# A change to a kernel

A Trainium2 kernel in Tile. Each change is traced through the code before it is run; then its result is given, and at the end why.

## The inputs

From the reference program:

~~~python
D_MODEL = 1024
BATCH = 1
SEQ = 256
DEPTH = 2
CHUNK = 64
Q_BLOCK = 128
NORM_EPS = 1e-6
DA_HEADS = 4
DA_DK = 64
DA_DV = 2 * DA_DK
HG_HEADS = 4
HG_DK = 128
HG_DV = 128
ML_HEADS = 4
ML_DK = 128
ML_DV = 128
ML_CONV = 4
N_BRANCH = 3
BRANCH_W = 512
D_FF = 2816
N_EXPERTS = 8
TOP_K = 2
N_DENSE = (DEPTH + 1) // 2
N_MOE = DEPTH // 2
A_QK = DA_HEADS * DA_DK
COLS = (('a_q1', A_QK), ('a_q2', A_QK), ('a_k1', A_QK), ('a_k2', A_QK),
        ('a_v', DA_HEADS * DA_DV),
        ('b_q', HG_HEADS * HG_DK), ('b_f', HG_HEADS * HG_DK),
        ('b_i', HG_HEADS * HG_DV), ('b_g', HG_HEADS * HG_DV),
        ('c_qk', 2 * ML_HEADS * ML_DK), ('c_v', ML_HEADS * ML_DV),
        ('c_o', ML_HEADS * ML_DV), ('c_i', ML_HEADS), ('c_f', ML_HEADS),
        ('gate', N_BRANCH * D_MODEL))
COL_NAMES = tuple(n for n, _ in COLS)
COL_OFFSETS = tuple(int(v) for v in np.cumsum([s for _, s in COLS])[:-1])
D_IN = sum(s for _, s in COLS)
HEAD_DIM = 64
BLOCK = 128
def setup_inputs(seed=0):
    out = dict(first_inputs(seed))
    for name, value in second_inputs(seed + 1).items():
        if name != "x":
            out[name + "_2"] = value
    return out
def setup_inputs(seed=0):
    import zlib
    import numpy as np
    out = dict(_drawn_inputs(seed))
    spreads = {}
    factors = {'norm1_w': 4.677,
     'norm2_w': 2.999,
     'c_conv_b': 6.889,
     'a_qnorm_w': 8.0,
     'a_knorm_w': 7.431,
     'a_lambda_q1': 4.753,
     'a_lambda_k1': 4.701,
     'a_lambda_q2': 5.926,
     'a_lambda_k2': 5.13,
     'a_subln_w': 8.0,
     'b_lb_logits': 3.675,
     'b_gnorm_w': 8.0,
     'c_igate_b': 64.0,
     'c_norm_w': 8.0,
     'moe_router_b': 6.972,
     'norm_g_2': 8.0,
     'fox_q_norm_2': 8.0,
     'fox_k_norm_2': 8.0,
     'dsw_q_norm_2': 8.0,
     'dsw_k_norm_2': 8.0}
    for name, (base, spread) in spreads.items():
        noise = np.random.default_rng([zlib.crc32(name.encode()), seed]).standard_normal(out[name].shape)
        drawn = base * np.exp(spread * noise) if base else spread * noise
        out[name] = __import__('jax').numpy.asarray(drawn.astype(out[name].dtype))
    for name, factor in factors.items():
        out[name] = (out[name] * factor).astype(out[name].dtype)
    return out
~~~

## The kernel

This version passes the check below. Parts that the changes do not touch are left out, as marked.

~~~python
import heapq
import itertools
import math
from contextlib import ExitStack, contextmanager
import numpy as np
import concourse.bass as bass
from concourse import mybir
F32 = mybir.dt.float32
F32R = mybir.dt.float32r
BF = mybir.dt.bfloat16
I32 = mybir.dt.int32
U32 = mybir.dt.uint32
# ... lines 13 to 17 left out
PSUM = bass.MemoryType.PSUM
D = 1024
FF = 2816
EPS = 1e-6
NEG, LARGE = -float(2.0 ** 100), 3e38
MODS = "sh1", "sc1", "g1", "sh2", "sc2", "g2"
TAGS = {
    "raw": (8192, 5), "wh": (4096, 4), "wl": (4096, 4), "hh": (8192, 1), "hl": (8192, 1), "macc": (4096, 1),
    "g": (4096, 2), "F4": (4096, 3), "M4": (4096, 2), "Y4": (4096, 4), "G4": (4096, 3),
    "P2": (2080, 7), "T2": (2080, 5), "E2": (2048, 6), "r": (256, 8), "sp": (64, 20), "sa": (64, 20),
}
BANKS = {"pa": 3, "pb": 4, "pt": 1}
FILLER, FIRST = -30000.0, 1e7
SWITCH, WAIT, URGENT, LOOK, RELEASE, TICK = 3000.0, 100.0, 20.0, 300.0, 1000.0, 10240 / 3
# ... lines 32 to 35 left out
class Op:
    __slots__ = ("eng", "fn", "tiles", "dur", "table", "preds", "succs", "left", "ready", "prio", "bytes", "cols", "bias", "wait", "at", "name", "fns")
ENGINES = {"tensor": "PE", "vector": "DVE", "scalar": "ACT", "gpsimd": "POOL", "sync": "SP"}
TABLE = {AF.Exp: "exp", AF.Tanh: "exp", AF.Ln: "ln", AF.Silu: "silu", AF.Sin: "sin"}
class Recorder:
    def __init__(s, tc):
        s.tc, s.nc = tc, tc.nc
        s.tag_of, s.order = {}, {}
        s.reset()
# ... lines 45 to 51 stand in the diff
        if t not in s.tag_of:
            return None
        if s.tag_of[t] in BANKS:
            return t, 0, 128, 0, 1
        size = mybir.dt.size(ap.dtype)
        p, f = divmod(ap.offset, step)
        ext = sum(abs(k) * (c - 1) for k, c in list(ap.ap)[1:]) + 1
# ... lines 59 to 65 stand in the diff
        op = Op()
        op.eng, op.bias, op.wait = ENGINES[engine], s.bias, s.wait
        op.fn = lambda: getattr(getattr(s.nc, engine), method)(*args, **kw)
        aps = [x for x in args[1:] if hasattr(x, "tensor")] + [
            x for k, x in kw.items() if hasattr(x, "tensor") and k != "accum_out"]
        outs = [args[0]] + ([kw["accum_out"]] if kw.get("accum_out") is not None else [])
        s.cost(op, method, args, kw, outs[0], aps)
        op.name = method, outs[0].tensor.name, [z.tensor.name for z in aps]
        rd = [r for r in map(s.region, aps) if r]
# ... lines 75 to 80 stand in the diff
            first.append(op)
        first = first[0] if first else None
        i = len(s.ops) - (first is not None and first is not op)
        preds = set()
        hit = lambda a, b: a[1] < b[2] and b[1] < a[2] and a[3] < b[4] and b[3] < a[4]
        for r in rd:
            ws, rs = s.hist.setdefault(r[0], ([], []))
            preds.update(j for q, j in ws if hit(q, r))
            if s.tag_of[r[0]] in BANKS:
                preds.update(j for q, j in rs if s.ops[j].eng != op.eng)
            rs.append((r, i))
        for r in wr:
            ws, rs = s.hist.setdefault(r[0], ([], []))
            preds.update(j for q, j in ws if hit(q, r))
            preds.update(j for q, j in rs if j != i and hit(q, r))
            inside = lambda q: r[1] <= q[1] and q[2] <= r[2] and r[3] <= q[3] and q[4] <= r[4]
            ws[:] = [z for z in ws if not inside(z[0])] + [(r, i)]
            rs[:] = [z for z in rs if z[1] == i or not inside(z[0])]
        if first is not None and first is not op:
            preds.discard(i)
# ... lines 101 to 107 stand in the diff
        op.preds = preds
        s.ops.append(op)
    def cost(s, op, method, args, kw, out, ins):
        op.table, op.bytes, op.cols = None, 0, 0
        n = int(np.prod(out.shape[1:]))
        if method == "dma_start":
            op.dur = {"SP": 60, "ACT": 650, "POOL": 1000}[op.eng]
            op.bytes = int(np.prod(out.shape)) * mybir.dt.size(out.dtype)
        elif op.eng == "PE":
# ... lines 117 to 123 left out
            op.dur = c / 2.4 + (14 if dt == F32R else 2)
            op.cols = c * ins[0].shape[0] / 128
        elif op.eng == "ACT":
            func = args[2]
            op.table = TABLE.get(func)
            psum = s.tag_of.get(ins[0].tensor.name) in BANKS
            extra = sum(hasattr(kw.get(k), "tensor") for k in ("bias", "scale", "accum_out"))
            op.dur = n / 1.2 + (51 if psum else 94) + 94 * extra
        elif op.eng == "DVE":
            if method == "tensor_reduce":
                n = int(np.prod(ins[0].shape[1:]))
            if method == "reciprocal":
                n *= 6
            fast = method in ("tensor_scalar", "tensor_copy", "memset") and all(
                z.dtype in (F32, F32R) and s.tag_of.get(z.tensor.name) not in BANKS for z in ins)
            pointers = sum(hasattr(z, "tensor") for z in args[2:]) if method == "tensor_scalar" else (
                hasattr(args[2], "tensor") if method == "scalar_tensor_tensor" else 0)
            op.dur = n / 0.96 * (0.5 if fast else 1.0) + 68 + 61 * pointers
        else:
            op.dur = 400 + 150 * n if ALU.pow in args else 270 + max(n - 8, 0) * 2
    def flush(s, hold=()):
        ops = s.ops
        N = len(ops)
        lat = lambda a, b: LATENCY[a.eng].get(b.eng, 200)
        for op in ops:
            op.succs, op.left, op.ready = [], len(op.preds), 0.0
        for i, op in enumerate(ops):
            for j in op.preds:
                ops[j].succs.append(i)
        uses, line, seen = {}, {}, {}
        for i, op in enumerate(ops):
            for t in op.tiles:
                uses[t] = uses.get(t, 0) + 1
                if t not in seen:
                    seen[t] = i
                    tag = s.tag_of[t]
                    if tag:
                        line.setdefault(tag, []).append(t)
        heir = {t: seen[u] for tag, q in line.items() for t, u in zip(q, q[TAGS[tag][1] if tag in TAGS else BANKS[tag]:])}
        rest = 0.0
        for i in range(N - 1, -1, -1):
            op = ops[i]
            tail = max((ops[j].prio + lat(op, ops[j]) for j in op.succs), default=0.0)
            for t in op.tiles:
                if heir.get(t, -1) > i:
                    tail = max(tail, ops[heir[t]].prio + RELEASE)
            op.prio = tail + op.dur + (2000 + op.bytes / 360 if op.bytes else 0)
            if op.eng == "PE":
                rest += op.dur
                op.prio = max(op.prio, rest)
        for op in ops:
            op.prio += op.bias
        pos = {t: k for q in line.values() for k, t in enumerate(q)}
        nxt = {tag: 0 for tag in line}
        free = {tag: (TAGS[tag][1] if tag in TAGS else BANKS[tag]) for tag in line}
        got = set()
        engines = ["PE", "DVE", "ACT", "POOL", "SP"]
        avail = {e: [] for e in engines}
        busy = {e: 0.0 for e in engines}
# ... lines 183 to 186 left out
        window, columns, full = TICK, 0.0, False
        def can(op):
            need = {}
            for t in op.tiles:
                if t not in got:
                    tag = s.tag_of[t]
                    if tag:
                        need.setdefault(tag, []).append(pos[t])
# ... lines 195 to 202 left out
        for i, op in enumerate(ops):
            if op.left == 0:
                avail[op.eng].append(i)
        push(0.0, "tick", None)
        while events:
            now = events[0][0]
            while events and events[0][0] <= now + 1e-9:
                _, _, kind, what = heapq.heappop(events)
                if kind == "done":
                    for t in ops[what].tiles:
# ... lines 213 to 216 left out
            while again:
                again = False
                for e in engines:
# ... lines 220 to 222 left out
                    for k, i in enumerate(avail[e]):
                        op = ops[i]
                        if op.ready > now + LOOK:
                            continue
                        v = op.prio - op.wait * max(0.0, op.ready - now)
                        if e == "ACT" and op.table and op.table != table:
                            v -= SWITCH
                        if (score is None or v > score) and can(op):
                            best, score = k, v
                    if best is None:
                        continue
                    i = avail[e][best]
                    op = ops[i]
# ... lines 236 to 248 left out
                        table = op.table
                    dur = op.dur
                    if e == "PE":
                        while now >= window:
                            full, columns, window = columns >= 3060, 0.0, window + TICK
                        columns += op.cols
                        if not full:
                            dur *= 2
                    busy[e] = start + dur
                    end = busy[e]
                    if op.bytes:
                        dma_free = max(dma_free, end + 1400) + op.bytes / 360
                        end = dma_free + 300
                    op.at = now
                    order.append(i)
                    push(busy[e], "tick", None)
                    push(end + 130, "done", i)
                    for j in op.succs:
                        q = ops[j]
                        q.left -= 1
                        q.ready = max(q.ready, end + lat(op, q))
                        if q.left == 0:
                            avail[q.eng].append(j)
# ... lines 272 to 276 left out
        with s.tc.manual_schedule():
            for i in order:
                ops[i].fn()
        s.reset()
class Queue:
    def __init__(s, rec, name):
        s.rec, s.name = rec, name
    def __getattr__(s, method):
        return lambda *args, **kw: s.rec.add(s.name, method, args, kw)
def mm3(nc, out, a, b, first, last):
    nc.tensor.matmul(out, a[0], b[0], start=first, stop=False)
    nc.tensor.matmul(out, a[0], b[1], start=False, stop=False)
    nc.tensor.matmul(out, a[1], b[0], start=False, stop=last)
def weave(*parts):
    at = [0] * len(parts)
    live = set(range(len(parts)))
    while live:
        i = min(live, key=lambda i: (at[i] + 0.5) / parts[i][1])
        at[i] += 1
        if next(parts[i][0], live) is live:
# ... lines 297 to 300 left out
class Net:
    def __init__(s, tc, A, out, tap=None):
        s.tc, s.A, s.out = tc, A, out
        s.nc = s.rec = Recorder(tc)
        s.tap = tap or (lambda *a: None)
        s.ctx = ExitStack()
        s.fill, s.filling = [], True
        s.wh, s.wl, s.raws = itertools.repeat("wh"), itertools.repeat("wl"), itertools.repeat("raw")
# ... lines 309 to 316 left out
        s.rec.tag_of[tile.tensor.name] = tag
        return tile
    def c(s, shape, dt=F32, name="c"):
        return s.note(s.cp.tile(shape, dt, name=s.nm(name)), None)
    def t(s, shape, tag, dt=F32):
        size, bufs = TAGS[tag]
        assert int(np.prod(shape[1:])) * mybir.dt.size(dt) <= size, (tag, shape)
        return s.note(s.wp.tile(shape, dt, name=s.nm(tag), tag=tag, bufs=bufs, padded_shape=None), tag)
    def ps(s, tag, shape=(128, 512), dt=F32):
        return s.note(s.pp.tile(list(shape), dt, name=s.nm(tag), tag=tag, bufs=BANKS[tag]), tag)
    def consts(s):
        nc = s.nc
        s.dmat = s.c([128, 256], name="dmat")
        nc.gpsimd.iota(s.dmat, pattern=[[1, 256]], base=0, channel_multiplier=-1,
                       allow_small_or_imprecise_dtypes=True)
        s.ident = s.c([128, 128], name="ident")
# ... lines 333 to 354 left out
        p = s.ps("pb")
# ... lines 356 to 359 left out
    def load_cond(s):
        nc, A = s.nc, s.A
        cc = s.rows([A["c"][0].rearrange("(a b) -> a b", b=128)], nc.scalar)
        th = s.c([128, 8])
        nc.scalar.activation(th, cc, AF.Tanh, scale=0.5)
# ... lines 365 to 386 left out
    def masks_mixer(s):
        nc = s.nc
        m0, m1 = s.t([128, 1024], "G4"), s.t([128, 1024], "G4")
        nc.bias = FIRST
        s.sel = m0[0:4, 512:1024].rearrange("p (h k) -> p h k", h=4)
        nc.gpsimd.iota(s.sel, pattern=[[1, 4], [0, 128]], base=0, channel_multiplier=-1,
                       allow_small_or_imprecise_dtypes=True)
        pj = s.t([128, 128], "T2", I32)
        jj = s.t([128, 128], "T2", I32)
        nc.gpsimd.iota(pj, pattern=[[0, 128]], base=0, channel_multiplier=1)
        nc.gpsimd.iota(jj, pattern=[[1, 128]], base=0, channel_multiplier=0)
        s.reset = m1[:, 512:1024]
        nc.gpsimd.iota(s.reset, pattern=[[0, 8], [1, 64]], base=0, channel_multiplier=0,
                       allow_small_or_imprecise_dtypes=True)
        nc.bias = -20000.0
# ... lines 402 to 430 left out
        nc.bias = 0.0
# ... lines 432 to 437 left out
    def evac_split(s, ps, hi, lo, scale=1.0):
        nc = s.nc
        nc.scalar.activation(hi, ps, AF.Copy, scale=scale)
        nc.vector.scalar_tensor_tensor(lo, ps, scale, hi.bitcast(F32), ALU.mult, ALU.subtract)
    def chunk(s, src, mode, tags=None):
        nc = s.nc
        KT, C = src.shape[0] // 128, src.shape[1]
        pieces = {}
        k1 = 0
        while k1 < KT:
            k0, tag = k1, next(s.raws)
            kt = min(TAGS[tag][0] // 2048, KT - k0)
            k1 = k0 + kt
            raw = s.t([128, kt, C], tag)
            nc.sync.dma_start(raw, src[k0 * 128:k1 * 128].rearrange("(k p) c -> p k c", p=128))
            for i in range(0, C if mode == "c" else kt, 256 if mode == "c" else 2):
                r = raw[:, :, i:i + 256] if mode == "c" else raw[:, i:i + 2]
                pieces[(k0 // 4, i // 256) if mode == "c" else (k0 + i) // 2] = [r, None]
        if s.filling:
            s.do_fill()
        def split(key):
            p = pieces[key]
            if p[1] is None:
                r = p[0]
                shape = [128, r.shape[1], r.shape[2]]
                h, l = next(tags) if tags else (next(s.wh), next(s.wl))
                hi, lo = s.t(shape, h, F32R), s.t(shape, l, F32R)
                nc.scalar.activation(hi, r, AF.Copy)
                nc.vector.tensor_tensor(lo, r, hi.bitcast(F32), ALU.subtract)
                p[1] = (hi, lo)
            return p[1]
        def get(k, c0, c1):
            if mode == "c":
                o = c0 // 256 * 256
# ... lines 472 to 477 stand in the diff
        raw = s.t([128, KT, C], "r")
        nc.gpsimd.dma_start(raw, src.rearrange("(k p) c -> p k c", p=128))
        hi, lo = s.t([128, KT, C], "r", F32R), s.t([128, KT, C], "r", F32R)
        nc.scalar.activation(hi, raw, AF.Copy)
        nc.vector.tensor_tensor(lo, raw, hi.bitcast(F32), ALU.subtract)
        return lambda k, c0, c1: (hi[:, k, c0:c1], lo[:, k, c0:c1])
    def do_fill(s, n=1):
        for _ in range(min(n, len(s.fill))):
            s.fill.pop(0)()
    def fm(s, W, x, j, out, KT=8):
        for k in range(KT):
            mm3(s.nc, out, W(k, j * 128, j * 128 + 128), x(k), k == 0, k == KT - 1)
    def tm(s, W, x, c0, c1, KT=8, apart=False, step=1):
        block = lambda z, b: z[:, b * 128:b * 128 + 128] if step == 1 else z.rearrange("p (m h) -> p h m", h=2)[:, b]
        out = [s.ps("pa") for _ in range(2)]
        for k, b in [(k, b) for b in range(2) for k in range(KT)] if apart else [(k, b) for k in range(KT) for b in range(2)]:
            a = tuple(block(z, b) for z in x(k))
            mm3(s.nc, out[b][:, 0:c1 - c0], a, W(k, c0, c1), k == 0, k == KT - 1)
        return out
    def mod_parts(s, l, part, tag="macc"):
        nc = s.nc
        st = {}
        def load(i):
            raw = s.t([128, 2, 1024], "raw")
            cols = slice(part * 1024, part * 1024 + 1024)
            src = s.A["w_mod"][l, i * 256:i * 256 + 256, cols].rearrange("(k p) c -> p k c", p=128)
            cond = [s.cond[:, i * 2 + k:i * 2 + k + 1] for k in range(2)]
            if i == 3:
                for k in range(2):
                    nc.sync.dma_start(raw[:, k], src[:, k])
            else:
                nc.sync.dma_start(raw, src)
# ... lines 510 to 512 left out
            for k in range(2):
                if i == 0 and k == 0:
                    nc.vector.tensor_scalar(acc, raw[:, k], cond[k], None, ALU.mult)
                else:
                    nc.vector.scalar_tensor_tensor(acc, raw[:, k], cond[k], acc, ALU.mult, ALU.add)
# ... lines 518 to 520 left out
    def mod_finish(s, l, part, acc):
        nc = s.nc
        if MODS[part][0] == "s":
            p = s.ps("pa")
# ... lines 525 to 530 left out
        else:
            g = s.t([128, 1024], "g")
            src = s.A["b_mod"][l, part * 1024:part * 1024 + 1024]
            nc.gpsimd.dma_start(g, bass.AP(tensor=src.tensor, offset=src.offset, ap=[[0, 128], [1, 1024]]))
            for n in range(2):
                p = s.ps("pa")
                sl = slice(n * 512, n * 512 + 512)
# ... lines 538 to 540 left out
    def norm(s, col, sc=None, sh=None):
# ... lines 542 to 547 left out
        hh, hl = s.t([128, 8, 256], "hh", F32R), s.t([128, 8, 256], "hl", F32R)
        for b in range(2):
            nc.wait = WAIT
            s.finish(b)
            nc.wait = URGENT
            xb, ss = s.x[b], s.t([128, 1], "sp")
# ... lines 554 to 558 left out
            k0 = 0
            for n in (1, 1, 2, 4):
                p = s.ps("pb", (128, n, 128))
# ... lines 562 to 570 left out
                hi, lo = (z[:, k0:k0 + n, b * 128:b * 128 + 128] for z in (hh, hl))
# ... lines 572 to 574 left out
        nc.wait = WAIT
        s.finish = lambda b: None
        s.hh, s.hl = hh, hl
# ... lines 578 to 585 left out
        on = s.t([128, 4, 128], "E2")
# ... lines 587 to 593 left out
        p = s.ps("pb", (128, 2, 256))
# ... lines 595 to 598 left out
    def mixer(s, l):
        nc, A = s.nc, s.A
        W = A["w_in"][l]
# ... lines 602 to 604 left out
        s.filling = False
# ... lines 606 to 611 left out
        q2, k2, b2 = [], [], []
        wq, wf = [], []
        def b_qf(hp):
            if not wq:
                wq.append(s.chunk(W[:, 1536:2048], "c"))
            p = s.ps("pa", (128, 2, 256))
            for e in range(2):
                s.fm(wq[0], x, 2 * hp + e, p[:, e])
            th = s.t([128, 512], "T2")
# ... lines 621 to 628 left out
            p = s.ps("pa", (128, 2, 256))
# ... lines 630 to 635 left out
        sg = s.t([128, 2, 512], "M4")
        def b_g():
            wg = s.chunk(W[:, 3072:3584], "k")
            for b, p in enumerate(s.tm(wg, x, 0, 512)):
                th = s.t([128, 512], "T2")
# ... lines 641 to 644 left out
        qkc, vc, qk, va, more = [], [], [], [], {}
        def c_qk():
            for ch in range(2):
                wc = s.chunk(W[:, 3584 + ch * 512:4096 + ch * 512], "c")
                for hp in range(2):
                    p = s.ps("pa", (128, 2, 256))
# ... lines 651 to 671 left out
        def a_qk():
            for ch in range(2):
# ... lines 674 to 676 left out
                for b, p in enumerate(s.tm(w, x, 0, 512)):
                    n = s.head_norm(p, 8)
                    pt = s.ps("pt", (128, 4, 128))
# ... lines 680 to 696 left out
        yb = pair()
        for _ in b_qf(0):
            pass
        weave((b_att(), 18), (seq(b_qf(1), b_g(), a_qk(), c_rows(), c_o(), c_qk(), c_v()), 17))
        s.filling = True
# ... lines 702 to 708 left out
        ya = pair()
# ... lines 710 to 712 left out
        for _ in s.merge(l, 0, ya, x, "last", m):
# ... lines 714 to 716 left out
    def out_proj(s, w, y, g):
# ... lines 718 to 720 left out
        wc = s.chunk(w[:, 512:1024], "k")
        def finish(b):
            p = s.ps("pa")
# ... lines 724 to 727 left out
    def out_early(s, w, y, early, st):
        for n in range(2):
            wc = s.chunk(w[:, n * 512:n * 512 + 512], "k")
            ps = [s.ps("pa"), s.ps("pa" if n == 0 else "pt")]
# ... lines 732 to 746 left out
    def add_x(s, p, g, b, n):
        nc = s.nc
        xs = s.x[b][:, n * 512:n * 512 + 512]
        if g is None:
            nc.vector.tensor_tensor(xs, p, xs, ALU.add)
        else:
            t = s.t([128, 512], "E2")
            nc.vector.tensor_tensor(t, p, g[:, n * 512:n * 512 + 512], ALU.mult)
            nc.vector.tensor_tensor(xs, t, xs, ALU.add)
# ... lines 756 to 758 left out
    def merge(s, l, i, y, x, place, out=None):
# ... lines 760 to 765 left out
                p = s.ps("pa", (128, 2, 256))
# ... lines 767 to 772 left out
                p = s.ps("pa", (128, 2, 256))
# ... lines 774 to 813 left out
        nc.scalar.activation(lf, u, AF.Ln, bias=1.0)
# ... lines 815 to 837 left out
            p = s.ps("pb", (128, 4, 128))
# ... lines 839 to 869 left out
        p = s.ps("pb", (128, 2, 128))
# ... lines 871 to 893 left out
        o = s.ps("pb", (128, 4, 128))
# ... lines 895 to 921 left out
        th = s.t([128, 512], "T2")
        nc.scalar.activation(th, a, AF.Tanh, scale=0.5)
# ... lines 924 to 929 left out
        nc.scalar.activation(u, u, AF.Ln, bias=1.0)
        nc.vector.scalar_tensor_tensor(r, z, 0.0, u, ALU.min, ALU.subtract)
    def c_rows(s, l, src, x):
        nc, A = s.nc, s.A
        raw = s.t([128, 8, 8], "r")
        nc.gpsimd.dma_start(raw, src.rearrange("(k p) c -> p k c", p=128))
        wide, w = s.t([128, 8, 128], "wl"), s.t([128, 8, 128], "wh", F32R)
# ... lines 937 to 943 left out
        p = s.ps("pa", (128, 256))
# ... lines 945 to 949 left out
        bias = s.gate_b[l]
# ... lines 951 to 964 left out
        pt = s.ps("pt", (128, 4, 4))
# ... lines 966 to 972 left out
    def c_heads(s, l, hp, q, k, rows, vc, so, yc):
        nc = s.nc
        M3, acol, em = rows
        nums = [s.ps("pb", (128, 2, 130)) for _ in range(2)]
# ... lines 977 to 979 left out
            pe = s.ps("pb", (128, 384))
# ... lines 981 to 985 left out
            pq = s.ps("pb", (128, 384))
# ... lines 987 to 1004 left out
        rec, r2 = s.t([128, 4], "sa"), s.t([128, 4], "sa")
# ... lines 1006 to 1010 left out
        on = s.t([128, 4, 128], "E2")
# ... lines 1012 to 1041 left out
    def a_lambda(s, l, lam_init):
# ... lines 1043 to 1046 left out
        pr, e = s.t([1, 2, 64], "T2"), s.t([1, 2], "sa")
# ... lines 1048 to 1053 left out
        p = s.ps("pt")
# ... lines 1055 to 1058 left out
    def a_heads(s, hp, qT, kT, va, neglam, sub, ya):
        nc = s.nc
        o = s.ps("pb", (128, 4, 128))
        for b in range(2):
            nk = 128 * (b + 1)
            ps = [s.ps("pb", (128, 2, 256)) for _ in range(2)]
            for e, p in enumerate(ps):
                bias = s.biasA[:, 2 * hp + e:2 * hp + e + 1, 256 - nk:256]
# ... lines 1067 to 1073 left out
            for e, p in enumerate(ps):
# ... lines 1075 to 1086 left out
                pt = s.ps("pb", (128, 256))
                for kb in range(b + 1):
                    nc.tensor.transpose(pt[:, kb * 128:kb * 128 + 128], a[:, kb * 128:kb * 128 + 128], s.ident)
                at = s.t([128, 256], "E2")
# ... lines 1091 to 1097 left out
    def ffn(s, then=None):
        nc, A = s.nc, s.A
        x = s.norm(s.norms[:, 16:24], s.mod[0, "sc2"], s.mod[0, "sh2"])
        w1, w3, w2 = A["ffn_w1"][0], A["ffn_w3"][0], A["ffn_w2"][0]
        y = [[s.ps("pb") for _ in range(2)] for _ in range(2)]
        narrow = FF - FF // 512 * 512
        cuts = [(0, 512), (512, narrow)] + [(c0, 512) for c0 in range(512 + narrow, FF, 512)]
        for c0, C in cuts:
            ng = C // 256
            gh, gl = s.t([128, 2 * ng, 256], "Y4", F32R), s.t([128, 2 * ng, 256], "Y4", F32R)
            if c0 == 0:
                wa = s.chunk(w1[:, 0:C], "k", iter((("M4", "M4"), ("Y4", "Y4"), ("wh", "wl"), ("wh", "wl"))))
                pa = s.tm(wa, x, 0, C, apart=True)
# ... lines 1111 to 1118 left out
                    p = s.ps("pt", (128, 4, 128))
# ... lines 1120 to 1122 left out
            else:
                wa = s.chunk(w1[:, c0:c0 + C], "c")
                sg = []
                for jp in range(ng):
                    p = s.ps("pa", (128, 2, 256))
# ... lines 1128 to 1133 left out
                for jp in range(ng):
                    p = s.ps("pa", (128, 2, 256))
# ... lines 1136 to 1139 left out
                    sl = slice(2 * jp, 2 * jp + 2)
# ... lines 1141 to 1157 left out
    def moe(s):
        nc, A = s.nc, s.A
        x = s.norm(s.norms[:, 24:32], s.mod[1, "sc2"], s.mod[1, "sh2"])
        raw, rw, rb = s.t([128, 8, 8], "r"), s.t([128, 8, 16], "E2", F32R), s.t([128, 8], "sa")
# ... lines 1162 to 1164 left out
        src = A["moe_router_b"][0]
        nc.gpsimd.dma_start(rb, bass.AP(tensor=src.tensor, offset=src.offset, ap=[[0, 128], [1, 8]]))
        iota8 = s.t([128, 8], "sa")
        nc.gpsimd.iota(iota8, pattern=[[1, 8]], base=0, channel_multiplier=0, allow_small_or_imprecise_dtypes=True)
        s.selb = s.c([128, 2, 8], BF, name="selb")
        s.self = s.c([128, 2, 8], name="self")
        s.comb = s.c([128, 2, 8], name="comb")
        for b in range(2):
            p = s.ps("pb")
            for k in range(8):
                hi, lo = (z[:, b * 128:b * 128 + 128] for z in x(k))
                for z, n in ((hi, 16), (lo, 8)) if k == 0 else ((lo, 8), (hi, 16)):
                    nc.tensor.matmul(p[:, 0:n], z, rw[:, k, 0:n], start=k == 0 and n == 16, stop=k == 7 and n == 16)
            lt = s.t([128, 8], "sa")
            nc.vector.tensor_tensor(lt, p[:, 0:8], rb, ALU.add)
            nc.vector.tensor_tensor(lt, lt, p[:, 8:16], ALU.add)
            mx, sm = s.t([128, 1], "sa"), s.t([128, 1], "sa")
            nc.vector.tensor_reduce(mx, lt, AX.X, ALU.max, negate=True)
            pr = s.t([128, 8], "sa")
            nc.scalar.activation(pr, lt, AF.Exp, bias=mx, accum_out=sm)
            nc.vector.reciprocal(sm, sm)
            nc.vector.tensor_scalar(pr, pr, sm, None, ALU.mult)
            top, ix, ixf = s.t([128, 8], "sa"), s.t([128, 8], "sa", U32), s.t([128, 2], "sa")
            nc.vector.max(top, pr)
            nc.vector.max_index(ix, top, pr)
# ... lines 1190 to 1192 left out
            w = s.t([128, 2], "sa")
            nc.vector.tensor_scalar(w, top[:, 0:2], sm, None, ALU.mult)
            oh = [s.t([128, 8], "sa") for _ in range(2)]
# ... lines 1196 to 1200 left out
            nc.vector.scalar_tensor_tensor(s.comb[:, b], oh[1], w[:, 1:2], oh[0], ALU.mult, ALU.add)
        tri = s.t([128, 128], "T2", BF)
        nc.vector.tensor_scalar(tri, s.dmat[:, :128], 0.0, None, ALU.is_gt)
        one = s.t([128, 128], "T2", BF)
        nc.vector.memset(one, 1.0)
        p = s.ps("pt")
        nc.tensor.matmul(p[:, 0:8], tri, s.selb[:, 0], start=True, stop=True)
        nc.tensor.matmul(p[:, 8:16], one, s.selb[:, 0], start=True, stop=False)
        nc.tensor.matmul(p[:, 8:16], tri, s.selb[:, 1], start=False, stop=True)
        nc.tensor.matmul(p[:, 16:24], one, s.selb[:, 0], start=True, stop=False)
        nc.tensor.matmul(p[:, 16:24], one, s.selb[:, 1], start=False, stop=True)
        s.pos = s.c([128, 2, 8], name="pos")
        nc.vector.tensor_copy(s.pos, p[:, 0:16].rearrange("p (b e) -> p b e", b=2))
# ... lines 1214 to 1221 stand in the diff
                for k4 in range(0, 8, 4):
                    p = s.ps("pa", (128, 512))
                    for k in range(4):
# ... lines 1225 to 1247 stand in the diff
                        if base:
                            q = s.t([128, 1], "sa")
                            nc.vector.tensor_scalar(q, pos, float(base), None, ALU.subtract)
# ... lines 1251 to 1335 stand in the diff
        for jp in range(2):
            p = s.ps("pa", (128, 2, 256))
            for e in range(2):
                s.fm(wc, x, 2 * jp + e, p[:, e])
            th = s.t([128, 2, 256], "T2")
            nc.scalar.activation(th, p, AF.Tanh, scale=0.5)
            nc.vector.scalar_tensor_tensor(out[:, 2 * jp:2 * jp + 2], th, 1.0, p, ALU.add, ALU.mult)
            yield
    def fox_setup(s):
# ... lines 1345 to 1354 left out
    def fox(s):
        nc, A = s.nc, s.A
        W = A["fox_w_in_2"][0]
# ... lines 1358 to 1361 left out
        def proj(hf, T, v):
            for i in range(2):
                w = s.chunk(W[:, i * 1024 + hf * 512:i * 1024 + hf * 512 + 512], "k")
                t = s.t([128, 4, 256], (("F4", "F4"), ("macc", "g"))[hf][i])
                for b, p in enumerate(s.tm(w, x, 0, 512, apart=hf + i == 0)):
                    n = s.head_norm(p, 8)
                    pt = s.ps("pt", (128, 4, 128))
                    for j in range(4):
                        nc.tensor.transpose(pt[:, j], n[:, 2 * j:2 * j + 2].rearrange("p h d -> p (h d)"), s.ident)
                    nc.scalar.activation(t[:, :, b * 128:b * 128 + 128], pt, AF.Copy, scale=(qs, ks)[i])
                T.append(t)
                yield
            w = s.chunk(W[:, 2048 + hf * 512:2560 + hf * 512], "k")
            for b, p in enumerate(s.tm(w, x, 0, 512)):
# ... lines 1376 to 1381 left out
        for _ in proj(0, T[0], v[0]):
# ... lines 1383 to 1389 left out
        p = s.ps("pa")
# ... lines 1391 to 1412 left out
        nc.gpsimd.iota(pid, pattern=[[-1, 16]], base=0, channel_multiplier=1, allow_small_or_imprecise_dtypes=True)
# ... lines 1414 to 1419 left out
                o = s.ps("pb", (128, 2, 2, 65))
                ps = [s.ps("pb", (128, 384)) for _ in range(2)]
# ... lines 1422 to 1444 left out
        sg = [s.t([128, 4, 256], "G4") for _ in range(2)]
        zs = [[s.t([128, 4, 256], "Y4", F32R) for _ in range(2)] for _ in range(2)]
        for _ in s.gates(W[:, 3072:3584], x, sg[0]):
# ... lines 1448 to 1450 left out
        for _ in attend(1, T[1], v[1]):
            pass
        nc.bias = FILLER
        for _ in s.out_early(A["fox_w_out_2"][0], y, 4, st):
            pass
        nc.bias = 0.0
# ... lines 1457 to 1461 left out
    def flip(s, ex, n):
        nc = s.nc
        pt = s.ps("pb", (128, n, 128))
# ... lines 1465 to 1471 left out
        r, on = s.t([128, 2, 2], "sa"), s.t([128, 2, 2, 64], "E2")
        nc.vector.reciprocal(r, o[:, :, :, 64])
        nc.vector.tensor_tensor(on, o[:, :, :, 0:64], r[:, :, :, None].to_broadcast([128, 2, 2, 64]), ALU.mult)
        p = s.ps("pb", (128, 256))
# ... lines 1476 to 1516 left out
    def dsw_setup(s):
# ... lines 1518 to 1520 left out
        for i, n in enumerate(("q", "k")):
            src = A[f"dsw_{n}_norm_2"][0, :, 0:16]
# ... lines 1523 to 1536 left out
        nc.gpsimd.iota(pid, pattern=[[0, 1]], base=0, channel_multiplier=1, allow_small_or_imprecise_dtypes=True)
# ... lines 1538 to 1560 left out
    def dsw(s):
        nc, A = s.nc, s.A
        W = A["dsw_w_in_2"][0]
        x = s.norm(s.norms[:, 40:48])
        parity = lambda z: z.rearrange("p j (h m) -> p j m h", h=2)
        def proj(qt, T, V):
            for g in range(3):
                t = s.t([128, 4, 256], (("F4", "F4", "M4"), ("F4", "macc", "M4"))[qt % 2][g])
                for i in range(2):
                    w = s.chunk(W[:, (3 * i + g) * 1024 + qt * 256:(3 * i + g) * 1024 + qt * 256 + 256], "c")
                    for b, p in enumerate(s.tm(w, x, 0, 256, apart=qt + g == 0)):
                        n = s.head_norm(p, 4)
                        tb, tc = s.rc[:, 3 * i + g, b], s.rs[:, 3 * i + g, b]
# ... lines 1574 to 1579 left out
                        pt = s.ps("pt", (128, 2, 128))
# ... lines 1581 to 1583 left out
                        if i == 0 or g > 0:
                            to, pt = parity(to)[:, :, b * 64:b * 64 + 64], pt.rearrange("p j (m h) -> p j m h", h=2)
# ... lines 1586 to 1597 left out
        def attend(qt, T, V):
            z = zs[qt]
            for pr in range(2):
                o = s.ps("pb", (128, 2, 2, 65))
                q, k = ([[T[g][64 * e:64 * e + 64, i + pr] for g in range(3)] for e in range(2)] for i in (0, 2))
                vh = lambda g, kb, e: V[g][:, kb, pr * 2 + e]
                for b in range(2):
                    sl = slice(b * 128, b * 128 + 128)
                    ps = [s.ps("pb") for _ in range(2)]
# ... lines 1607 to 1623 left out
        sg = [s.t([128, 4, 256], "G4") for _ in range(2)]
        pj = [([], []) for _ in range(4)]
        for _ in seq(proj(0, *pj[0]), s.gates(W[:, 9216:9728], x, sg[0])):
# ... lines 1627 to 1631 left out
        for _ in attend(3, *pj[3]):
            pass
        nc.bias = FILLER
        for _ in s.out_early(A["dsw_w_out_2"][0], y, 6, st):
            pass
        nc.bias = 0.0
        s.out_late(y, 6, st)
    def run(s, phases=("mix0", "ffn", "mix1", "moe", "fox", "dsw")):
        s.mod, s.halves = {}, {}
# ... lines 1641 to 1694 left out
def kernel(**inputs):
# ... lines 1696 to 1700 left out
    for name in _INS:
        a = np.ascontiguousarray(inputs[name])
        arrays[f"in_{name}"] = a
        args[name] = nc.dram_tensor(f"in_{name}", a.shape, mybir.dt.from_np(a.dtype), kind="ExternalInput").ap()
# ... lines 1705 to 1709 left out
~~~

## The check

Each version is built for the chip and then run in the instruction-level simulator with its race detector on. The run must end, and the outputs must be finite and agree with the reference within bounds. A version can fail by a data race, a semaphore race, a deadlock, NaN or inf, wrong values, a read of memory that it has not written, or a refusal by the build. The simulator fills memory that was never written with NaN and refuses most reads of bytes that still belong to an earlier tile. Tile gives a tile its slot at its first write; tiles of one tag take their slots in the order in which the code first writes them, while other ready work may be reordered; a deadlock over slots is found when the kernel is built. The race detector takes semaphore waits and drains, with what follows from them, as order. Queue order serves between TensorE's matmuls and transposes, except in the row-tile case below; on another engine it does not order a compute instruction's write after an earlier compute instruction's read, whatever the distance. It also counts as data races, when nothing orders them, two engines on one PSUM bank and 32-partition quadrant, reads included; two matmuls from different row tiles of one tiling mode into one bank and quadrant; and two Pool instructions in which different Q7 cores both read or both write the same 16 partitions, the cores being counted from each operand's start partition. A wait on an engine's compute instruction covers its earlier compute instructions. Most reads of SBUF or PSUM bytes last written under another tensor's name are refused, padding included.

## Change 1, to the kernel above

~~~diff
--- before.py
+++ after.py
@@ -45,7 +45,7 @@
         for name in ENGINES:
             setattr(s, name, Queue(s, name))
     def reset(s):
-        s.ops, s.hist, s.bias, s.wait, s.joined = [], {}, 0.0, WAIT, None
+        s.ops, s.hist, s.bias, s.wait, s.joined, s.strips = [], {}, 0.0, WAIT, None, {}
     def region(s, ap):
         t = ap.tensor.name
         step, n = ap.ap[0]
@@ -59,7 +59,7 @@
         return t, p, p + n, f * size, (f + ext) * size
     @contextmanager
     def join(s):
-        s.joined = []
+        s.joined, s.strips = [], {}
         yield
         s.joined = None
     def add(s, engine, method, args, kw):
@@ -75,6 +75,12 @@
         wr = [r for r in map(s.region, outs) if r]
         op.tiles = sorted({r[0] for r in rd + wr})
         first = s.joined
+        if first is not None:
+            place = lambda z: (z.offset // z.ap[0][0] // 32, (z.offset // z.ap[0][0] + z.ap[0][1] + 31) // 32)
+            cells = [(r, c) for r in range(*place(aps[0])) for c in range(*place(outs[0]))]
+            end = max(s.strips.get(z, 0.0) for z in cells) + op.dur
+            s.strips.update((z, end) for z in cells)
+            op.dur = max(s.strips.values())
         if first is not None and not first:
             op.fns = [op.fn]
             op.fn = lambda: [f() for f in op.fns]
@@ -101,7 +107,7 @@
             first.preds |= preds
             first.tiles = sorted(set(first.tiles) | set(op.tiles))
             first.fns.append(op.fn)
-            first.dur += op.dur * 0.5
+            first.dur = op.dur
             first.cols += op.cols
             return
         preds.discard(i)
@@ -472,6 +478,18 @@
                 return tuple(x[:, k % 4, c0 - o:c1 - o] for x in split((k // 4, c0 // 256)))
             return tuple(x[:, k % 2, c0:c1] for x in split(k // 2))
         return get
+    def wide(s, src):
+        KT, C = src.shape[0] // 128, src.shape[1]
+        at = []
+        while len(at) < KT:
+            k0, tag = len(at), next(s.raws)
+            kt = min(TAGS[tag][0] // 4096, KT - k0)
+            raw = s.t([128, kt, C], tag)
+            s.nc.sync.dma_start(raw, src[k0 * 128:(k0 + kt) * 128].rearrange("(k p) c -> p k c", p=128))
+            at += [raw[:, k] for k in range(kt)]
+        if s.filling:
+            s.do_fill()
+        return lambda k: at[k]
     def thin(s, src):
         nc = s.nc
         KT, C = src.shape[0] // 128, src.shape[1]
@@ -1214,8 +1232,15 @@
         cnt, cnti = s.t([1, 1], "sa"), s.c([1, 1], I32, name="cnti")
         nc.vector.tensor_reduce(cnt, p[0:1, 16:24], AX.X, ALU.max)
         nc.vector.tensor_copy(cnti, cnt)
-        s.slots = s.c([128, 128], name="slots")
-        nc.gpsimd.iota(s.slots, pattern=[[1, 128]], base=0, channel_multiplier=0, allow_small_or_imprecise_dtypes=True)
+        s.slots = s.c([128, 256], name="slots")
+        for c, n, m in ((0, 2, 64), (128, 4, 32)):
+            nc.gpsimd.iota(s.slots[:, c:c + 128], pattern=[[0, n], [1, m]], base=c // 2, channel_multiplier=0,
+                           allow_small_or_imprecise_dtypes=True)
+        s.g2s = s.t([128, 768], "M4")
+        for c, n, m in ((0, 2, 512), (512, 4, 256)):
+            for i in range(n):
+                sl = slice(i * 128 // n, (i + 1) * 128 // n)
+                nc.vector.tensor_copy(s.g2s[sl, c:c + m], s.mod[1, "g2"][sl, i * m:(i + 1) * m])
         s.th, s.tl = ([s.t([128, 1024], z, F32R) for z in tags] for tags in (("macc", "G4"), ("F4", "g")))
         for b in range(2):
             for src, dst in ((s.hh, s.th[b]), (s.hl, s.tl[b])):
@@ -1225,23 +1250,29 @@
                         nc.tensor.transpose(p[:, k * 128:k * 128 + 128],
                                             src[:, k4 + k, b * 128:b * 128 + 128].bitcast(F32), s.ident)
                     nc.scalar.activation(dst[:, k4 * 128:k4 * 128 + 512], p, AF.Copy)
-        s.raws = itertools.chain(["raw"] * 5 + ["Y4"] * 4 + ["hh", "hl"], itertools.repeat("raw"))
-        s.wh, s.wl = itertools.cycle(["wh"] * 4 + ["M4"]), itertools.cycle(["wl"] * 4 + ["M4"])
+        s.raws = itertools.cycle(("raw", "wh", "wl"))
         s.experts(0)
-        s.wh, s.wl = itertools.repeat("wh"), itertools.repeat("wl")
+        s.raws = itertools.repeat("raw")
         s.rec.flush()
         s.nc = s.tc.nc
         _, vals = s.nc.values_load_multi_w_load_instructions(cnti, min_val=0, max_val=256)
-        with s.tc.If(vals[0] > 128):
-            s.experts(128)
+        for base in (96, 192):
+            with s.tc.If(vals[0] > base):
+                s.experts(base)
         s.nc = s.rec
     def experts(s, base):
         nc, A = s.nc, s.A
+        def strips(pa, pb, xa, xb, w, first, last):
+            n = w.shape[1] // 2
+            with s.rec.join():
+                for i in range(2):
+                    nc.tensor.matmul(pa[64 * i:64 * i + 64, 0:n], xa, w[:, i * n:i * n + n], start=first, stop=last)
+            with s.rec.join():
+                for i in range(n // 128):
+                    nc.tensor.matmul(pb[32 * i:32 * i + 32], xb, w[:, i * 256:i * 256 + 256], start=first, stop=last)
         for e in range(8):
-            if e % 2 == 0 and e and base == 0:
-                s.raws = itertools.chain(["raw"] * 8, ["hh", "hl"], itertools.repeat("raw"))
             if e % 2 == 0:
-                G = [s.t([128, 2, 128], "E2", F32R) for _ in range(2)]
+                G = [s.t([128, 2, 256], "E2", F32R) for _ in range(2)]
                 for b in range(2):
                     for i in range(2):
                         pos = s.pos[:, b, e + i:e + i + 1]
@@ -1251,85 +1282,95 @@
                             pos = q
                         nc.vector.tensor_scalar(G[b][:, i], s.slots, pos, s.self[:, b, e + i:e + i + 1],
                                                 ALU.is_equal, ALU.mult)
-                tag = ("Y4",) * 4 if e % 4 == 2 else ("F4", "F4", "G4", "G4")
-                X = [s.t([128, 4, 256], z, F32R) for z in tag]
+                X = [s.t([128, 4, 2, 128], z) for z in (("Y4",) * 2 if e % 4 == 2 else ("F4",) * 2)]
                 for k2 in range(0, 8, 2):
-                    for i, th in enumerate((s.th, s.tl)):
-                        p = s.ps("pa", (128, 2, 256))
-                        for k in range(2):
-                            f = (k2 + k) * 128
+                    p = s.ps("pa", (128, 2, 256))
+                    for k in range(2):
+                        f = (k2 + k) * 128
+                        for i, th in enumerate((s.th, s.tl)):
                             for b in range(2):
-                                nc.tensor.matmul(p[:, k], th[b][:, f:f + 128], G[b].rearrange("p i t -> p (i t)"),
-                                                 start=b == 0, stop=b == 1)
-                        nc.scalar.activation(X[2 * i + k2 // 4][:, k2 % 4:k2 % 4 + 2], p, AF.Copy)
+                                nc.tensor.matmul(p[:, k], th[b][:, f:f + 128], G[b][:, :, 64:192], start=i + b == 0,
+                                                 stop=i + b == 2)
+                    nc.scalar.activation(X[k2 // 4][:, k2 % 4:k2 % 4 + 2].rearrange("p k i t -> p k (i t)"), p, AF.Copy)
                 GTs, cws = [], []
                 for i in range(2):
-                    p = s.ps("pt")
-                    for b in range(2):
-                        nc.tensor.transpose(p[:, b * 128:b * 128 + 128], G[b][:, i].bitcast(F32), s.ident)
-                    for b in range(2):
-                        nc.tensor.matmul(p[:, 256:264], G[b][:, i].bitcast(F32), s.comb[:, b], start=b == 0, stop=b == 1)
-                    GT, cw = s.t([128, 256], "E2", F32R), s.t([128, 1], "sa")
-                    nc.scalar.activation(GT, p[:, 0:256], AF.Copy)
-                    nc.vector.tensor_copy(cw, p[:, 256 + e + i:257 + e + i])
+                    p = s.ps("pt", (128, 2, 256))
+                    for j in range(2):
+                        for b in range(2):
+                            nc.tensor.transpose(p[:, j, b * 128:b * 128 + 128],
+                                                G[b][:, i, j * 128:j * 128 + 128].bitcast(F32), s.ident)
+                    GT, cw = s.t([128, 2, 256], "E2", F32R), s.t([128, 2], "sa")
+                    nc.scalar.activation(GT, p, AF.Copy)
+                    p = s.ps("pt", (128, 2, 8))
+                    for j in range(2):
+                        for b in range(2):
+                            nc.tensor.matmul(p[:, j], G[b][:, i, j * 128:j * 128 + 128].bitcast(F32), s.comb[:, b],
+                                             start=b == 0, stop=b == 1)
+                    nc.vector.tensor_copy(cw, p[:, :, e + i])
                     GTs.append(GT)
                     cws.append(cw)
-            o = e % 2 * 128
-            xk = lambda k: (X[k // 4][:, k % 4, o:o + 128], X[2 + k // 4][:, k % 4, o:o + 128])
-            GT, cw = GTs[e % 2], cws[e % 2]
+            xa, xb = (lambda k, o=o, n=n: X[k // 4][:, k % 4, e % 2, o:o + n] for o, n in ((0, 64), (64, 32)))
+            cw = cws[e % 2]
             w1, w3, w2 = A["moe_w1"][0, e], A["moe_w3"][0, e], A["moe_w2"][0, e]
-            y = [s.ps("pb") for _ in range(2)]
-            def turn(c0, C, g):
-                kt = C // 128
-                p = s.ps("pt", (128, kt, 128))
-                for k in range(kt):
-                    nc.tensor.transpose(p[:, k], g[:, k * 128:k * 128 + 128], s.ident)
-                gh, gl = s.t([128, kt, 128], "P2", F32R), s.t([128, kt, 128], "P2", F32R)
-                s.evac_split(p, gh, gl)
-                return c0, C, gh, gl
-            def down(c0, C, gh, gl):
-                kt = C // 128
-                for n in range(2):
-                    w = s.chunk(w2[c0:c0 + C, n * 512:n * 512 + 512], "k")
-                    for k in range(kt):
-                        mm3(nc, y[n], (gh[:, k], gl[:, k]), w(k, 0, 512), c0 == 0 and k == 0, c0 + C == FF and k == kt - 1)
+            ya, yb = s.ps("pb"), s.ps("pb", (128, 256))
+            def turn(c0, C, ga, gb):
+                ts = []
+                for g, n, m in ((ga, C // 256, 128), (gb, 2, C // 8)):
+                    p, t = s.ps("pt", (128, n, 128)), s.t([128, n, 128], "P2")
+                    for k in range(n):
+                        nc.tensor.transpose(p[:, k, 0:m], g[0:m, k * 128:k * 128 + 128], s.ident[0:m, 0:m])
+                    nc.scalar.activation(t[:, :, 0:m], p[:, :, 0:m], AF.Copy)
+                    ts.append(t)
+                return c0, C, *ts
+            def down(c0, C, ta, tb):
+                w, n = s.wide(w2[c0:c0 + C]), C // 256
+                for k in range(C // 128):
+                    strips(ya, yb, ta[:, k % n, k // n * 64:k // n * 64 + 64], tb[:, k % 2, k // 2 * 32:k // 2 * 32 + 32], w(k),
+                           c0 + k == 0, c0 + C == FF and k == C // 128 - 1)
             last = None
-            for c0 in range(0, FF, 512):
-                C = min(512, FF - c0)
-                pr = []
-                for i, w in enumerate((w1, w3)):
-                    wc = s.chunk(w[:, c0:c0 + C], "k")
-                    p = s.ps("pa")
-                    for k in range(8):
-                        mm3(nc, p[:, 0:C], xk(k), wc(k, 0, C), k == 0, k == 7)
-                    pr.append(p)
-                    if i == 0:
-                        sg = s.t([128, 512], "T2")
-                        nc.scalar.activation(sg[:, 0:C], p[:, 0:C], AF.Silu)
-                        if last:
-                            last = turn(*last)
-                g = s.t([128, 512], "T2")
-                nc.vector.tensor_tensor(g[:, 0:C], sg[:, 0:C], pr[1][:, 0:C], ALU.mult)
+            for c0, C in ((0, 1024), (1024, 1024), (2048, 768)):
+                n, m = C // 2, C // 8
+                pa, pb = s.ps("pa"), s.ps("pa", (128, 2, 256))
+                w = s.wide(w1[:, c0:c0 + C])
+                for k in range(8):
+                    strips(pa, pb[:, 0], xa(k), xb(k), w(k), k == 0, k == 7)
+                ga, gb = s.t([128, 512], "T2"), s.t([128, 256], "T2")
+                nc.scalar.activation(ga[:, 0:n], pa[:, 0:n], AF.Silu)
+                if last:
+                    last = turn(*last)
+                w, pa = s.wide(w3[:, c0:c0 + C]), s.ps("pa")
+                for k in range(8):
+                    strips(pa, pb[:, 1], xa(k), xb(k), w(k), k == 0, k == 7)
+                nc.vector.tensor_tensor(ga[:, 0:n], ga[:, 0:n], pa[:, 0:n], ALU.mult)
+                nc.scalar.activation(gb[0:m], pb[0:m, 0], AF.Silu)
+                nc.vector.tensor_tensor(gb[0:m], gb[0:m], pb[0:m, 1], ALU.mult)
                 if last:
                     down(*last)
-                last = (c0, C, g)
+                last = (c0, C, ga, gb)
             down(*turn(*last))
             if e % 2 == 0:
-                yh, yl = s.t([128, 2, 1024], "hh", F32R), s.t([128, 2, 1024], "hl", F32R)
-            for n in range(2):
-                sl = slice(n * 512, n * 512 + 512)
+                yh, yl = s.t([128, 2, 768], "hh", F32R), s.t([128, 2, 768], "hl", F32R)
+            for j, (y, sl) in enumerate(((ya, slice(0, 512)), (yb, slice(512, 768)))):
                 hi, lo = yh[:, e % 2, sl], yl[:, e % 2, sl]
-                t = s.t([128, 512], "T2")
-                nc.vector.scalar_tensor_tensor(t, y[n], cw, s.mod[1, "g2"][:, sl], ALU.mult, ALU.mult)
+                t = s.t([128, sl.stop - sl.start], "T2")
+                nc.vector.scalar_tensor_tensor(t, y, cw[:, j:j + 1], s.g2s[:, sl], ALU.mult, ALU.mult)
                 nc.scalar.activation(hi, t, AF.Copy)
                 nc.vector.tensor_tensor(lo, t, hi.bitcast(F32), ALU.subtract)
-            for b, n in [(b, n) for b in range(2) for n in range(2)] if e % 2 else []:
-                sl = slice(n * 512, n * 512 + 512)
-                p = s.ps("pa")
-                for i, z in enumerate((yh, yl)):
-                    for j in range(2):
-                        nc.tensor.matmul(p, GTs[j][:, b * 128:b * 128 + 128], z[:, j, sl], start=i + j == 0, stop=i + j == 2)
-                s.add_x(p, None, b, n)
+            for b in range(2) if e % 2 else ():
+                ps = [s.ps("pa", (128, 2, 256)) for _ in range(2)]
+                with s.rec.join():
+                    for z, j in [(z, j) for z in (yh, yl) for j in range(2)]:
+                        for n, p in enumerate(ps):
+                            sl = slice(64 * n, 64 * n + 64)
+                            nc.tensor.matmul(p.rearrange("p q c -> p (q c)"), GTs[j][sl, 0, b * 128:b * 128 + 128],
+                                             z[sl, j, 0:512], start=z is yh and j == 0, stop=False)
+                    for z, j in [(z, j) for z in (yh, yl) for j in range(2)]:
+                        for q in (0, 2, 1, 3):
+                            sl = slice(32 * q, 32 * q + 32)
+                            nc.tensor.matmul(ps[q // 2][:, q % 2], GTs[j][sl, 1, b * 128:b * 128 + 128],
+                                             z[sl, j, 512:768], start=False, stop=z is yl and j == 1 and q % 2 == 1)
+                for n, p in enumerate(ps):
+                    s.add_x(p.rearrange("p q c -> p (q c)"), None, b, n)
     def gates(s, w, x, out):
         nc = s.nc
         wc = s.chunk(w, "c")
~~~

### Trace

1. The hunks in order.
- `reset`, `join`, `add`: a `strips` table feeds `op.dur` of joined ops. Only the schedule model changes.
- `wide`: new loader of unsplit fp32 weights, `kt = TAGS[tag][0] // 4096` k-tiles per raw tile, tag from `s.raws`.
- `slots` grows to [128,256] with two iotas; new `s.g2s` [128,768], tag M4, from `s.mod[1,"g2"]`.
- `s.raws` cycles raw, wh, wl; `If` blocks at bases 96 and 192.
- `strips`: column-tiled matmuls into `pa[64i:64i+64]` and `pb[32i:32i+32]`.
- `G` [128,2,256] E2; `X` two fp32 tiles; the gather sums hi and lo in one PSUM group; `GT` [128,2,256]; `cw` [128,2].
- `ya`, `yb` on tag pb; new `turn` and `down`; chunks 1024, 1024, 768; `yh`, `yl` [128,2,768].
- The scatter becomes joined row-tiled matmuls into two pa tiles.

2. Sizes. `wide`: raw gives [128,2,1024] = 8192 B; wh and wl give [128,1,1024] = 4096 B. `G`, `GT`: 2048 B against E2 2048. `X`: 4·2·128·4 = 4096. `g2s`: 3072 ≤ 4096. `turn`'s `t`: at most 4·128·4 = 2048 ≤ 2080. Every tile fits its tag, and only `slots` grows, by 512 B.

3. `slots`. For c=0, pattern [[0,2],[1,64]] gives 0..63 twice. For c=128, base 64 gives 64..95 four times. `G[b][:, :, 64:192]` therefore holds slots 0..63, then 64..95 twice, so `xa` (0:64) and `xb` (64:96) cover 96 slots. Bases 0, 96, 192 reach 288 ≥ 256 tokens. Both iotas are Pool writes starting at partition 0, so each core keeps its own 16 partitions.

4. Gather flags. `start=i + b == 0, stop=i + b == 2`: four matmuls per `p[:, k]`, first and last flagged. The k=1 start clears the bank's bits after group k=0 is complete; the data stays. `X` k-slots 0..7 are all written before `xa(0)`.

5. `strips` for w1 and w3. With C=1024, n=512: two strips of 64 partitions and four of 32, each on its own quadrants, so each `start` clears only its own. With C=768, n=384: three strips on partitions 0..95, and m = 96 limits the reads `pb[0:m, 0]`. Does the w3 start into `pb[:, 1]` damage `pb[:, 0]`? That group is finished and only bits are cleared. `gb`'s Silu comes after both. All these have K=128, one row tile.

6. `turn` and `down`. For C=768, `ga` partition half i holds features 384i + c; three transposes; `down` k=0..5 takes `ta[:, k % 3, k // 3 * 64:...]`: k=4 gives features 384+128 = 512, which is k·128. For `gb`, strip i holds features 256i + c; `tb[:, k % 2, k // 2 * 32:...]` at k=5 gives 512+128 = 640, correct; columns reach 96 = m, all written. `ya` halves hold output columns 0:512 and 512:1024, `yb` quadrants hold 256 each, matching `g2s`. `cw[:, j]` comes from the replicated `G` columns, so it matches per partition.

7. Slots. pb has 2 live tiles of 4. pa: `pa`, `pb`, second `pa` make 3 of 3, released by the Silu and multiplies before the next chunk. E2: `G`×2 and `GT`×2 make 4 of 6; `add_x` with `g` None takes none. hh: `s.hh` is released after the `th` transposes, before `yh`. F4: `s.tl[0]` plus two `X` is 3 of 3; the X at e=4 waits for experts 0 and 1, long done. Weight tiles are consumed in k order. No cycle over slots shows.

8. The scatter, first loop. For each (z, j), n=0 reads partitions 0..63 into `ps[0]`, n=1 reads partitions 64..127 into `ps[1]`. The row tiles differ but so do the banks, and each bank sees one 64-row tile only. Starts fall at `z is yh and j == 0`, once per bank.

9. The scatter, second loop. `sl = slice(32 * q, 32 * q + 32)` sets the row tile; the output is `ps[q // 2][:, q % 2]`, all 128 partitions. For z=yh, j=0 the order is:
- q=0: rows 0..31, `ps[0][:, 0]`
- q=2: rows 64..95, `ps[1][:, 0]`
- q=1: rows 32..63, `ps[0][:, 1]`
- q=3: rows 96..127, `ps[1][:, 1]`

`ps[0]` is (128,2,256) fp32, 2 KiB, one bank. q=0 and q=1 are different 32-row tiles of one tiling mode writing that bank on all four quadrants; q=2 and q=3 do the same in `ps[1]`. The pattern repeats for four (z, j) pairs, for both b and every odd e.

10. Does anything order q=0 before q=1? The columns are disjoint (0:256 against 256:512), so no data dependence exists. The Recorder's `preds` inside a join collapse into one op, whose `fns` emit the matmuls back to back; it adds no wait. Between two TensorE instructions on one bank Tile supplies queue order only. The q=2 matmul between them targets another bank and is no wait. The Trainium skill, page "PSUM — Partial Sum Buffer", states that different row tiles cannot access one bank at the same time, that software must synchronise them, and that such writes raise a collision or give wrong sums. The check exempts row tiles from queue order and counts this pair as a data race. Nothing printed closes it.

11. Values of that loop, for ranking. The first loop set the bits over all 512 columns, so the `start=False` writes accumulate; quadrant q of `z[:, j, 512:768]` lands in output columns 256q.., as `yb` laid them out. The arithmetic is right.

12. Build legality. `xa`, `xb` and the `wide` weights are both fp32. Outputs start at partitions 0, 32, 64, 96; operands of the scatter share their start partition. `g2s` copies keep source and destination on the same partitions. `yh`, `yl` are fully written for both experts before the scatter. `place(aps[0])` works on partition numbers only. The end of `flush`, which may test that all ops were placed, is left out.

13. In the `If` blocks `s.nc` is `tc.nc`; `s.rec.join()` only sets fields, and the matmuls go straight to Tile. The same scatter appears there, but the base-0 pass meets it first.

14. Weighing. Sizes, indices, flags and slots close. The pair of step 9 exists on every schedule and is reached at e=1, b=0 in `experts(0)`. A build refusal of the narrow fp32 matmuls or of tiles across the `If` blocks is possible but no printed line shows it. The forecast is a data race between the q=0 and q=1 row-tile matmuls in `ps[0]`.

Verdict before the run: it fails with a data race (chance of passing: 17 in 100).

### Result

The version failed with a data race.

~~~text
PsumBankConflict: PSUM bank conflict (core 0): PE WRITE(pa_1854_1917) and the earlier PE WRITE(pa_1854_1917) both use PSUM bank 5, partitions 0-31, and nothing orders them: the earlier instruction is PE instruction #6172 and engine PE is only synchronized with PE instructions through #6159. PSUM collision: two Tensor Engine matmuls from different row tiles (stationary operands at SBUF partitions 0 and 32, tiling mode 32x128) write the same PSUM bank quadrant (partitions 0-127 and 0-127) without ordering. The PE array runs different row tiles of one tiling mode concurrently; on trn2 this is NRT error 1004 (PSUM_COLLISION) at 4 or more fp32 columns per matmul and silently wrong sums at 1-2 columns.
Prior Instruction I-11003 :  PE Matmult out=[dt.float32@pa_1854_1917_set:[[512, 128], [1, 256]]] in=[dt.float32r@hh_1766_1829_set+512:[[1536, 32], [1, 256]], dt.float32r@E2_1678_1741_set+256:[[512, 32], [1, 128]]] start_tensor_calc=False stop_tensor_calc=False tile_size=(32, 128) tile_position=(0, 0) 
Current Instruction I-11005 :  PE Matmult out=[dt.float32@pa_1854_1917_set+256:[[512, 128], [1, 256]]] in=[dt.float32r@hh_1766_1829_set+49664:[[1536, 32], [1, 256]], dt.float32r@E2_1678_1741_set+16640:[[512, 32], [1, 128]]] start_tensor_calc=False stop_tensor_calc=False tile_size=(32, 128) tile_position=(32, 0) 
~~~

## Trying a fix

Steps 9 and 10 found this fault. Bank 5 is `ps[0]`; prior I-11003 is q=0 at tile position (0, 0), current I-11005 is q=1 at (32, 0) with out +256, in tiling mode 32x128. Each 32-row tile needs a bank of its own.

~~~diff
--- before.py
+++ after.py
@@ -1359,17 +1359,26 @@
             for b in range(2) if e % 2 else ():
                 ps = [s.ps("pa", (128, 2, 256)) for _ in range(2)]
-                with s.rec.join():
-                    for z, j in [(z, j) for z in (yh, yl) for j in range(2)]:
+                odd = [s.ps("pa", (128, 256)), s.ps("pt", (128, 256))]
+                zj = [(z, j) for z in (yh, yl) for j in range(2)]
+                def halves(parts):
+                    for z, j in parts:
                         for n, p in enumerate(ps):
                             sl = slice(64 * n, 64 * n + 64)
                             nc.tensor.matmul(p.rearrange("p q c -> p (q c)"), GTs[j][sl, 0, b * 128:b * 128 + 128],
-                                             z[sl, j, 0:512], start=z is yh and j == 0, stop=False)
-                    for z, j in [(z, j) for z in (yh, yl) for j in range(2)]:
+                                             z[sl, j, 0:512], start=z is yh and j == 0, stop=z is yl and j == 1)
+                with s.rec.join():
+                    halves(zj[:3])
+                    for z, j in zj:
                         for q in (0, 2, 1, 3):
                             sl = slice(32 * q, 32 * q + 32)
-                            nc.tensor.matmul(ps[q // 2][:, q % 2], GTs[j][sl, 1, b * 128:b * 128 + 128],
-                                             z[sl, j, 512:768], start=False, stop=z is yl and j == 1 and q % 2 == 1)
+                            nc.tensor.matmul(odd[q // 2] if q % 2 else ps[q // 2][:, 0],
+                                             GTs[j][sl, 1, b * 128:b * 128 + 128], z[sl, j, 512:768],
+                                             start=q % 2 == 1 and z is yh and j == 0,
+                                             stop=q % 2 == 1 and z is yl and j == 1)
+                    halves(zj[3:])
                 for n, p in enumerate(ps):
                     s.add_x(p.rearrange("p q c -> p (q c)"), None, b, n)
+                    xs = s.x[b][:, n * 512 + 256:n * 512 + 512]
+                    nc.vector.tensor_tensor(xs, odd[n], xs, ALU.add)
     def gates(s, w, x, out):
         nc = s.nc
~~~

Row tiles 0, 32, 64 and 96 now write four different banks, and the odd strips are added to `x` afterwards. The last full-width matmul closes each group in `ps`. The joined op needs three pa tiles of 3 and the single pt at once; per-tag order should allow that, but the left-out slot test of `flush` is a risk. Values in the `If` passes and a hidden later fault are the rest of the risk. Chance of passing: 73 in 100.

The patched version passed the check.

The pass confirms that one bank for each 32-row tile cures the collision. The try's "needs" is too strict, since a wait between the two row tiles would order them in one bank as well. The forecast's doubt about the left-out slot test did not come true. The patched version was not run on a chip. The scatter now holds all three pa tiles and the single pt, and each half needs one more vector add. The later closing matmul was not tested alone. The `If` passes share these lines, and no other printed place needs the repair.

## Why change 1 failed

The rule is in the message and in the Trainium skill, page "PSUM — Partial Sum Buffer": different row tiles of one tiling mode may not write one bank and quadrant unordered, even on disjoint columns. At 256 fp32 columns a chip raises error 1004, so the harm is real. Before the change the scatter read `GTs[j][:, b * 128:b * 128 + 128]`, all 128 partitions: one row tile, for which queue order is enough.

The trace in hindsight. Steps 9 and 10 decided it, and they hold. The first result settles most of step 14's doubt: the build accepted the narrow fp32 matmuls and the tiles used across the `If` blocks. Step 14's e=1 is likely; the message fixes b=0 and j=0 but not the expert. Step 7 rested partly on the left-out lines of `can` and `flush`; neither build met a deadlock over slots. The first run ended on the race before its outputs were compared. The patched version's pass supports the values traced in steps 3 and 6, and of step 11 the accumulation of the even strips and the placing of all four; the odd strips now start groups of their own. Neither result shows whether an `If` block was taken.

To carry over. When a change splits matmuls by the start partition of their operands, list row tile and PSUM bank for each matmul. Two row tiles of one tiling mode writing the same bank and quadrant can collide unless a wait or a drain orders them, even on disjoint columns.
